# A change to a kernel

A Trainium2 kernel in Tile for eight cores. Each change is traced through the code before it is run; then its result is given, and at the end why.

## The inputs

From the reference program:

~~~python
D_MODEL = 1024
BATCH = 1
SEQ = 512
DEPTH = 2
DEC_BATCH = 1
DEC_SEQ = 512
PAST_LEN = 128
N_META = 16
GRID_W = 64
Q_BLOCK = 128
RMS_EPS = 1e-6
ROPE_THETA = 10000.0
MLA_HEADS = 4
MLA_Q_RANK = 384
MLA_KV_RANK = 256
MLA_NOPE = 128
MLA_ROPE = 64
MLA_V = 128
MLA_QK = MLA_NOPE + MLA_ROPE
CONV_DIM = D_MODEL // 2
CONV_WIDTH = 3
IN0_SPLITS = (MLA_Q_RANK, MLA_KV_RANK, MLA_ROPE, CONV_DIM, CONV_DIM, CONV_DIM)
IN0_DIM = MLA_Q_RANK + MLA_KV_RANK + MLA_ROPE + 3 * CONV_DIM
MIX0_DIM = MLA_HEADS * MLA_V + CONV_DIM
GQA_Q_HEADS = 8
GQA_KV_HEADS = 2
GQA_GROUP = GQA_Q_HEADS // GQA_KV_HEADS
GQA_HEAD_DIM = 128
AXIAL_DIM = GQA_HEAD_DIM // 2
IN1_DIM = (GQA_Q_HEADS + 2 * GQA_KV_HEADS) * GQA_HEAD_DIM
MIX1_DIM = GQA_Q_HEADS * GQA_HEAD_DIM
FFN_HIDDEN = ((8 * D_MODEL + 3 * 256 - 1) // (3 * 256)) * 256
N_EVEN = (DEPTH + 1) // 2
N_ODD = DEPTH // 2
kernel_name = 'hybrid_mla_conv_gqa_axial_encoder'
_drawn_inputs = setup_float32
def setup_float32(seed: int = 0) -> dict:
    key = jax.random.key(0)
    ks = jax.random.split(key, 22)
    def dense(k, shape, fan_in):
        return jax.random.normal(k, shape, jnp.float32) * fan_in ** -0.5
    def gain(k, shape):
        return 1.0 + 0.02 * jax.random.normal(k, shape, jnp.float32)
    return {
        'x_prompt': jax.random.normal(ks[0], (BATCH, SEQ, D_MODEL), jnp.float32),
        'x_sample': jax.random.normal(ks[1], (DEC_BATCH, DEC_SEQ, D_MODEL), jnp.float32),
        'meta_tokens': jax.random.normal(ks[2], (N_META, D_MODEL), jnp.float32),
        'mix_norm_g': gain(ks[3], (DEPTH, D_MODEL)),
        'ffn_norm_g': gain(ks[4], (DEPTH, D_MODEL)),
        'mla_w_in': dense(ks[5], (N_EVEN, D_MODEL, IN0_DIM), D_MODEL),
        'mla_q_a_g': gain(ks[6], (N_EVEN, MLA_Q_RANK)),
        'mla_kv_a_g': gain(ks[7], (N_EVEN, MLA_KV_RANK)),
        'mla_w_uq': dense(ks[8], (N_EVEN, MLA_Q_RANK, MLA_HEADS * MLA_QK), MLA_Q_RANK),
        'mla_w_ukv': dense(ks[9], (N_EVEN, MLA_KV_RANK, MLA_HEADS * (MLA_NOPE + MLA_V)), MLA_KV_RANK),
        'mla_q_g': gain(ks[10], (N_EVEN, MLA_QK)),
        'mla_k_g': gain(ks[11], (N_EVEN, MLA_QK)),
        'conv_w': dense(ks[12], (N_EVEN, CONV_WIDTH, CONV_DIM), CONV_WIDTH),
        'even_w_out': dense(ks[13], (N_EVEN, MIX0_DIM, D_MODEL), MIX0_DIM),
        'gqa_w_qkv': dense(ks[14], (N_ODD, D_MODEL, IN1_DIM), D_MODEL),
        'gqa_q_g': gain(ks[15], (N_ODD, GQA_HEAD_DIM)),
        'gqa_k_g': gain(ks[16], (N_ODD, GQA_HEAD_DIM)),
        'odd_w_out': dense(ks[17], (N_ODD, MIX1_DIM, D_MODEL), MIX1_DIM),
        'ffn_w1': dense(ks[18], (DEPTH, D_MODEL, FFN_HIDDEN), D_MODEL),
        'ffn_w3': dense(ks[19], (DEPTH, D_MODEL, FFN_HIDDEN), D_MODEL),
        'ffn_w2': dense(ks[20], (DEPTH, FFN_HIDDEN, D_MODEL), FFN_HIDDEN),
    }
def setup_float32(seed=0):
    import zlib
    import numpy as np
    out = dict(_drawn_inputs(seed))
    spreads = {}
    factors = {'ffn_norm_g': 3.177,
     'mla_q_a_g': 8.0,
     'mla_kv_a_g': 8.0,
     'mla_q_g': 8.0,
     'mla_k_g': 8.0,
     'gqa_q_g': 24.251,
     'gqa_k_g': 23.796}
    for name, (base, spread) in spreads.items():
        noise = np.random.default_rng([zlib.crc32(name.encode()), seed]).standard_normal(out[name].shape)
        drawn = base * np.exp(spread * noise) if base else spread * noise
        out[name] = jnp.asarray(drawn.astype(out[name].dtype))
    for name, factor in factors.items():
        out[name] = (out[name] * factor).astype(out[name].dtype)
    return out
def setup_inputs():
    return {k: jnp.asarray(v).astype(jnp.bfloat16) for k, v in setup_float32(0).items()}
~~~

## The kernel

This version passes the check below.

~~~python
import numpy as np
import ml_dtypes
from concourse import mybir, bass
from concourse.libnrt import PhysicalAddress, get_dma_mask_from_physical, logical_to_physical_core_id
BF = mybir.dt.bfloat16
F16 = mybir.dt.float16
F32 = mybir.dt.float32
ACT = mybir.ActivationFunctionType
ALU = mybir.AluOpType
AX = mybir.AxisListType
POOL = mybir.EngineType.Pool
EPS = 1e-6
SQ = 0.25
NW = 9
GROUP = [list(range(8))]
ALL = ("core_a", "core_b", "hbm")
def input_shard_spec():
    return {
        "x_prompt": (None, ALL, None),
        "x_sample": (None, ALL, None),
        "meta_tokens": (ALL, None),
        "ffn_w1": (None, None, "hbm"),
        "ffn_w3": (None, None, "hbm"),
        "ffn_w2": (None, "hbm", None),
    }
def _tables():
    def freqs(dim):
        return (np.float32(10000.0) ** (-np.arange(0, dim, 2, dtype=np.float32) / np.float32(dim))).astype(np.float32)
    f = freqs(64)
    p = np.arange(128)
    fr = f[p % 32]
    sign = np.where(p % 64 < 32, -1.0, 1.0).astype(np.float32)
    out = np.zeros((8, 128, 4, 66), np.float32)
    for c in range(8):
        pos = np.concatenate([16 + 64 * c + np.arange(64), 2 * c + np.arange(2)]).astype(np.float32)
        a0 = fr[:, None] * pos[None, :]
        row = np.concatenate([np.full(64, c), np.zeros(2)]).astype(np.float32)
        col = np.concatenate([np.arange(64), np.zeros(2)]).astype(np.float32)
        a1 = np.where(p[:, None] < 64, fr[:, None] * row[None, :], fr[:, None] * col[None, :]).astype(np.float32)
        out[c, :, 0] = np.cos(a0)
        out[c, :, 1] = np.sin(a0) * sign[:, None]
        out[c, :, 2] = np.cos(a1)
        out[c, :, 3] = np.sin(a1) * sign[:, None]
    return out.reshape(8, 128, 4 * 66)
def _consts():
    ident = np.eye(128, dtype=np.float32)
    perm = np.zeros((128, 128), np.float32)
    for i in range(128):
        perm[(i // 64) * 64 + (i % 64 + 32) % 64, i] = 1.0
    return np.concatenate([ident, perm], axis=1)
def pair_send(tc, cc, out_ap, in_ap, sem):
    n = 0
    for arm in tc.SwitchCoreId([POOL], n=128):
        ph = logical_to_physical_core_id(arm.logical ^ 1, 0, trn_type="TRN2")
        pa = PhysicalAddress.from_phys(ph)
        mask = get_dma_mask_from_physical(arm.pa.phys, ph)
        n = bin(mask).count("1")
        cc.remote_dma(out_ap, in_ap, remote_sem=sem, pid=pa.pnc, routing_id=pa.rid, dma_engine_mask=mask)
    return n
def root_send(tc, cc, out, in_ap, sem):
    n = 0
    for arm in tc.SwitchCoreId([POOL], n=128):
        r = arm.logical % 8
        ph = logical_to_physical_core_id(arm.logical - r, 0, trn_type="TRN2")
        pa = PhysicalAddress.from_phys(ph)
        mask = get_dma_mask_from_physical(arm.pa.phys, ph)
        if arm.logical < 8:
            n += bin(mask).count("1")
        cc.remote_dma(out[:, r, :], in_ap, remote_sem=sem, pid=pa.pnc, routing_id=pa.rid, dma_engine_mask=mask)
    return n
def kernel(tc, ins, outs):
    nc = tc.nc
    nc.scalar.preload_act_table_set("natural_log_exp_and_others")
    with (
        tc.sbuf_pool(name="one", bufs=1) as one,
        tc.sbuf_pool(name="wp", bufs=1) as wp,
        tc.sbuf_pool(name="tmp", bufs=2) as tmp,
        tc.psum_pool(name="ps", bufs=1) as ps,
    ):
        Kernel(tc, nc, ins, outs, one, wp, tmp, ps).run()
class Kernel:
    def __init__(self, tc, nc, ins, outs, one, wp, tmp, ps):
        self.tc, self.nc, self.ins, self.outs = tc, nc, ins, outs
        self.one, self.wp, self.tmp, self.ps = one, wp, tmp, ps
        self.wdma = []
        self.depth = 3
        self.flip = 0
    def T(self, name, shape, dt, tag=None, bufs=1):
        return self.one.tile(shape, dt, name=name, tag=tag or name, bufs=bufs)
    def B(self, shape, dt, name):
        return self.tmp.tile(shape, dt, name=name, tag="big", bufs=8)
    def S2(self, dt=F32):
        return self.ps.tile([128, 2, 512 if dt == F32 else 1024], dt, name="pS", tag="S", bufs=2)
    def M(self, dt=F32):
        return self.ps.tile([128, 512 if dt == F32 else 1024], dt, name="pM", tag="M", bufs=4)
    def paced(self, ins):
        self.wdma.append(ins)
        if len(self.wdma) > self.depth:
            self.tc.add_manual_dep(
                ins.ins, self.wdma[-1 - self.depth].ins.name,
                mybir.DependencyInfo(mybir.DependencyClass.Sync, mybir.DependencyReason.DATA), reason="pace",
            )
    def wload(self, name, src, k, width, tag="wc", parts=4):
        bufs = NW if tag == "wc" else 1
        t = self.wp.tile([128, k, width], BF, name=name, tag=tag, bufs=bufs)
        step = (k + parts - 1) // parts
        for a in range(0, k, step):
            b = min(k, a + step)
            self.paced(self.nc.sync.dma_start(out=t[:, a:b, :], in_=src[:, a:b, :]))
        return t
    def wcols(self, name, w2d, c0, c1, **kw):
        v = w2d.rearrange("(k p) n -> p k n", p=128)
        return self.wload(name, v[:, :, c0:c1], w2d.shape[0] // 128, c1 - c0, **kw)
    def load_ffn13(self, l):
        w1, w3 = self.ins["ffn_w1"][l], self.ins["ffn_w3"][l]
        self.w1, self.w3 = [], []
        for i, (a, b) in enumerate([(0, 512), (512, 1024), (1024, 1408)]):
            self.w1.append(self.wcols(f"w1_{l}_{i}", w1, a, b))
            self.w3.append(self.wcols(f"w3_{l}_{i}", w3, a, b))
    def load_ffn2(self, l):
        v = self.ins["ffn_w2"][l].rearrange("(k p) n -> p k n", p=128)
        self.w2 = [self.wload(f"w2_{l}_{i}", v[:, a:b, :], b - a, 1024) for i, (a, b) in enumerate([(0, 4), (4, 8), (8, 11)])]
    def rstd(self, out, ss, n, eps=EPS, mul=1.0):
        self.nc.scalar.activation(out, ss, ACT.Ln, bias=eps / mul ** 2, scale=1.0 / n / mul ** 2)
        self.nc.scalar.activation(out, out, ACT.Exp, scale=-0.5)
    def mm(self, out, lhsT, rhs, start, stop):
        self.nc.tensor.matmul(out, lhsT, rhs, start=bool(start), stop=bool(stop))
    def warm(self, n):
        p = self.M()
        for _ in range(n):
            self.mm(p[:], self.ones[:], self.fill[:], True, True)
    def run(self):
        nc, tc, ins = self.nc, self.tc, self.ins
        T, B, S2, M, mm = self.T, self.B, self.S2, self.M, self.mm
        V, A, G = nc.vector, nc.scalar, nc.gpsimd
        xs = [T(f"x{s}", [66, 1024], BF, f"al{s}") for s in range(2)]
        ident_b = T("identb", [128, 128], BF)
        c16 = T("c16", [128, 256], F16)
        cb = nc.inline_tensor(np.eye(128, dtype=np.float32).astype(ml_dtypes.bfloat16), name="cident")
        cf = nc.inline_tensor(_consts().astype(np.float16), name="cperm")
        ct = nc.inline_tensor(_tables(), name="ctab")
        rows0, rowsA, rowsB = T("rows0", [16, 128], BF), T("rowsA", [9, 128], BF), T("rowsB", [30, 128], BF)
        nc.sync.dma_start(out=xs[0][0:64, :], in_=ins["x_prompt"][0])
        nc.scalar.dma_start(out=ident_b[:], in_=cb[:, :])
        nc.sync.dma_start(out=xs[1][0:64, :], in_=ins["x_sample"][0])
        for s in range(2):
            nc.scalar.dma_start(out=xs[s][64:66, :], in_=ins["meta_tokens"][:, :])
        nc.gpsimd.dma_start(out=rows0[:], in_=ins["mix_norm_g"].rearrange("l (k p) -> (l k) p", p=128))
        win = ins["mla_w_in"][0]
        wlq = self.wcols("wlq", win, 0, 384, tag="wlq", parts=4)
        wlk = self.wcols("wlk", win, 384, 704, tag="wlk", parts=2)
        wuq = self.wload("wuq", ins["mla_w_uq"][0].rearrange("(k p) n -> p k n", p=128), 3, 768, tag="wuq", parts=1)
        wukv = self.wload("wukv", ins["mla_w_ukv"][0].rearrange("(k p) n -> p k n", p=128), 2, 1024, tag="wukv", parts=1)
        wconv = [self.wcols(f"wconv{i}", win, 704 + 512 * i, 1216 + 512 * i) for i in (1, 2, 0)]
        self.depth = 3
        wout0 = [self.wcols(f"wo0_{i}", ins["even_w_out"][0], 512 * i, 512 * i + 512) for i in range(2)]
        self.load_ffn13(0)
        self.load_ffn2(0)
        nc.gpsimd.dma_start(out=rowsA[0:3, :], in_=ins["mla_q_a_g"].rearrange("o (k p) -> (o k) p", p=128))
        nc.gpsimd.dma_start(out=rowsA[3:5, :], in_=ins["mla_kv_a_g"].rearrange("o (k p) -> (o k) p", p=128))
        for i, nm in enumerate(["mla_q_g", "mla_k_g"]):
            nc.gpsimd.dma_start(out=rowsA[5 + 2 * i:6 + 2 * i, :], in_=ins[nm][:, 0:128])
            for j in range(2):
                nc.gpsimd.dma_start(out=rowsA[6 + 2 * i:7 + 2 * i, 64 * j:64 * j + 64], in_=ins[nm][:, 128:192])
        nc.gpsimd.dma_start(out=c16[:], in_=cf[:, :])
        pid_g = nc.gpsimd.partition_id()
        tab = T("tab", [128, 4, 66], F32)
        nc.gpsimd.dma_start(out=tab[:].rearrange("p a b -> p (a b)"), in_=ct[bass.ds(pid_g, 1), :, :].rearrange("o p f -> (o p) f"))
        nc.gpsimd.dma_start(out=rowsB[0:16, :], in_=ins["ffn_norm_g"].rearrange("l (k p) -> (l k) p", p=128))
        nc.gpsimd.dma_start(out=rowsB[16:28, :], in_=ins["conv_w"].rearrange("o j (k p) -> (o j k) p", p=128))
        nc.gpsimd.dma_start(out=rowsB[28:29, :], in_=ins["gqa_q_g"][:, :])
        nc.gpsimd.dma_start(out=rowsB[29:30, :], in_=ins["gqa_k_g"][:, :])
        ones = self.ones = T("ones", [128, 128], BF)
        self.fill = T("fill", [128, 512], BF)
        V.memset(ones[:], 1.0)
        V.memset(self.fill[:], 0.0)
        omask = T("omask", [128, 2, 128], BF)
        V.memset(omask[:], 0.0)
        for i in range(2):
            V.memset(omask[64 * i:64 * i + 64, i, :], 1.0)
        eone = T("eone", [128, 128], BF)
        V.memset(eone[:], 1.5)
        self.ident = c16[:, 0:128]
        perm = c16[:, 128:256]
        self.pbuf = [T(f"pbuf{i}", [128, 640], F16) for i in range(3)]
        self.vk = T("vk", [128, 5, 128], F16)
        for t in self.pbuf:
            G.memset(t[:, 528:640], 0.0)
        G.memset(self.vk[:, 4, :], 0.0)
        sndA = T("sndA", [128, 3, 8, 66], F16, "snd1")
        sndB = T("sndB", [64, 2, 8, 66], F16, "snd2")
        rcvA = T("rcvA", [128, 3, 8, 66], F16)
        rcvB = T("rcvB", [128, 2, 8, 66], F16)
        G.memset(rcvB[64:128], 0.0)
        esnd = T("esnd", [128, 32], F32)
        ercv = T("ercv", [128, 8, 32], F32)
        orcv0 = T("orcv0", [128, 8, 66], F16)
        kvrcv = T("kvrcv", [128, 2, 8, 66], F16)
        qrcv = [T(f"qrcv{i}", [128, 8, 64], F16) for i in range(2)]
        orcv1 = [T(f"orcv1_{i}", [128, 8, 64], F16) for i in range(2)]
        hrcv = [T("hrcv0", [128, 8, 132], F16), T("hrcv1", [128, 8, 128], F16)]
        rrcv = [T("rrcv0", [128, 132], F32), T("rrcv1", [128, 128], F32)]
        prcv0 = [T(f"prcv0_{i}", [128, 4, 132], F16) for i in range(2)]
        cuts = [(0, 384), (384, 768), (768, 1024)]
        prcv1 = [T(f"prcv1_{i}", [128, b - a], F16) for i, (a, b) in enumerate(cuts)]
        frcv = [T(f"frcv{i}", [128, 8, b - a], BF) for i, (a, b) in enumerate(cuts)]
        shared = [rcvA, rcvB, ercv, orcv0, kvrcv, *qrcv, *orcv1, *hrcv, *rrcv, *prcv0, *prcv1, *frcv]
        def bc(ap, n):
            return ap.unsqueeze(1).to_broadcast([ap.shape[0], n, ap.shape[-1]])
        def cols(ap, n):
            return ap.rearrange("p (a c) -> p a c", c=n)
        hT = T("hT", [128, 8, 132], F32, "hres", 2)
        hTs = hT[:].rearrange("p k (s c) -> p k s c", s=2)
        with tc.collective(replica_groups=GROUP, shared_outs=[t[:] for t in shared], sems=24) as cc:
            sem = iter(cc.sems)
            def a2a(dst, src, pat):
                s = next(sem)
                i = cc.remote_dma_broadcast_einops(dst, src, remote_sem=s, rearrange=pat)
                return lambda: cc.wait_inc(s, i, acquire=[dst])
            wp = M()
            xp = [M(BF)[:].rearrange("p (k c) -> p k c", k=8) for s in range(2)]
            gp0 = M(BF)
            with tc.manual_schedule(engines={mybir.EngineType.PE}):
                for n in (6, 1, 2):
                    for _ in range(n):
                        mm(wp[:], ones[:], self.fill[:], True, True)
                    if n == 6 or n == 1:
                        s = 0 if n == 6 else 1
                        for k in range(8):
                            nc.tensor.transpose(xp[s][:, k, 0:66], xs[s][:, 128 * k:128 * k + 128], ident_b[0:66, 0:66])
                        if s == 0:
                            nc.tensor.transpose(gp0[:, 0:16], rows0[:], ident_b[0:16, 0:16])
            gt0 = T("gt0", [128, 16], F32)
            V.tensor_copy(gt0[:], gp0[:, 0:16])
            hi0 = T("hi0", [128, 8, 132], F16, "hn", 3)
            lo0 = T("lo0", [128, 8, 132], F16, "hn", 3)
            sq0 = B([128, 8, 132], BF, "sq0")
            hi0s, lo0s, sq0s = (t[:].rearrange("p k (s c) -> p k s c", s=2) for t in (hi0, lo0, sq0))
            g0b = gt0[:, 0:8].unsqueeze(2).to_broadcast([128, 8, 66])
            for s in range(2):
                V.tensor_tensor(hi0s[:, :, s, :], xp[s][:, :, 0:66], g0b, op=ALU.mult)
                A.activation(sq0s[:, :, s, :], xp[s][:, :, 0:66], ACT.Square)
            f = [B([128, 8, 66], F32, f"f0{s}") for s in range(2)]
            for s in range(2):
                V.tensor_tensor(f[s][:], xp[s][:, :, 0:66], g0b, op=ALU.mult)
                V.tensor_tensor(lo0s[:, :, s, :], f[s][:], hi0s[:, :, s, :], op=ALU.subtract)
                A.copy(hTs[:, :, s, :], xp[s][:, :, 0:66])
            def latent(dst, w, i, m, hx, j, last=2):
                for k in range(8):
                    mm(dst, w[:, k, 128 * i:128 * i + m], hx[:, k, :], i == 0 and j == 0 and k == 0, i == last and j == 1 and k == 7)
            lk, lq = M(), M()
            gA, gB = T("gA", [128, 9], F32), T("gB", [128, 30], F32)
            r0 = T("r0", [128, 132], F32)
            r02 = B([128, 132], F32, "r02")
            cqs = B([128, 3, 132], F32, "cqs")
            sqc = B([128, 3, 132], BF, "sqc")
            cks = B([128, 2, 132], F32, "cks")
            sqk = B([128, 2, 132], BF, "sqk")
            krt = B([64, 132], F32, "krt")
            wq_h = wuq[:].rearrange("p k (h e) -> p k h e", h=4)
            wkv_h = wukv[:].rearrange("p k (h e) -> p k h e", h=4)
            wqr = T("wqr", [128, 3, 4, 64], BF)
            G.tensor_copy(wqr[:], wq_h[:, :, :, 128:192])
            wqr2 = wqr[:].rearrange("p k h e -> p k (h e)")
            cu = T("cu", [128, 4, 2, 70], F16)
            gb = T("gb", [128, 4, 132], F32)
            gcs = T("gcs", [128, 4, 132], F32, "al1")
            krs = T("krs", [128, 132], F16)
            krg = T("krg", [128, 132], F16)
            for t in (krs, krg):
                G.memset(t[64:128, :], 0.0)
            G.memset(cu[:], 0.0)
            pair = lambda t: t[:].rearrange("p (b t) c -> p b (t c)", b=2)
            flat = lambda t, i: t[:, i].rearrange("p r c -> p (r c)")
            nb = lambda ap: ap.rearrange("p (a c) -> p a c", a=2)
            def split(src, nt, g0, name):
                gb = gA[:, g0:g0 + nt].unsqueeze(2).to_broadcast([128, nt, 132])
                hi, lo = T(f"lhi{name}", [128, nt, 132], F16), T(f"llo{name}", [128, nt, 132], F16)
                fg = B([128, nt, 132], F32, "fg")
                V.tensor_tensor(hi[:], src, gb, op=ALU.mult)
                V.tensor_tensor(fg[:], src, gb, op=ALU.mult)
                V.tensor_tensor(lo[:], fg[:], hi[:], op=ALU.subtract)
                return hi, lo
            def up(dst, w, parts, nk):
                n = 0
                for j in range(2):
                    for k in range(nk):
                        mm(dst, w(k), parts[j][:, k, :], n == 0, n == 2 * nk - 1)
                        n += 1
            def conv(part, z, t):
                for k in range(8):
                    mm(z[:, 132 * (t % 2):132 * (t % 2) + 132], wconv[part][:, k, 128 * t:128 * t + 128], hi0[:, k, :], k == 0, k == 7)
            E = mybir.EngineType
            with tc.manual_schedule(engines={E.PE, E.DVE, E.Activation}):
                for i in range(3):
                    latent(lq[:, 132 * i:132 * i + 132], wlq, i, 128, hi0, 0)
                ssx = M()
                for k in range(8):
                    mm(ssx[:, 0:132], ones[:], sq0[:, k, :], k == 0, k == 7)
                self.rstd(r0[:], ssx[:, 0:132], 1024)
                for i in range(3):
                    latent(lq[:, 132 * i:132 * i + 132], wlq, i, 128, lo0, 1)
                gpA = M(BF)
                nc.tensor.transpose(gpA[:, 0:9], rowsA[:], ident_b[0:9, 0:9])
                A.copy(gA[:], gpA[:, 0:9])
                V.tensor_tensor(cqs[:], cols(lq[:, 0:396], 132), bc(r0[:], 3), op=ALU.mult)
                A.activation(sqc[:], cqs[:], ACT.Square)
                qhl = split(cqs[:], 3, 0, "q")
                for j, hx in enumerate((hi0, lo0)):
                    for i in (0, 2, 1):
                        m = 128 if i < 2 else 64
                        latent(lk[0:m, 132 * i:132 * i + 132], wlk, i, m, hx, j, 1)
                V.tensor_tensor(cks[:], cols(lk[:, 0:264], 132), bc(r0[:], 2), op=ALU.mult)
                A.activation(sqk[:], cks[:], ACT.Square)
                V.tensor_tensor(krt[:], lk[0:64, 264:396], r0[0:64, :], op=ALU.mult)
                khl = split(cks[:], 2, 3, "k")
                for t in range(3):
                    mm(ssx[:, 132:264], ones[:], sqc[:, t, :], t == 0, t == 2)
                eq, ek = T("eq", [128, 132], BF), T("ek", [128, 132], BF)
                qrs, qrg = T("qrs", [128, 264], F16), T("qrg", [128, 264], F16)
                rk, sv, wk = (B([128, 132], F32, nm) for nm in ("rk", "sv", "wk"))
                rotk = T("rotk", [64, 132], F32)
                rot = T("rotq", [128, 264], F32, "al3")
                t2, t2k = B([128, 264], F32, "t2"), B([64, 132], F32, "t2k")
                sqn, sqkn = B([128, 2, 264], F16, "sqn"), B([128, 2, 264], F16, "sqkn")
                rq, rkn = B([128, 2, 264], F32, "rq"), B([128, 2, 264], F32, "rkn")
                gpB = M(BF)
                qn, kn = [M()], [M(), M()]
                qn.append(M())
                qp = S2()
                for pr in range(2):
                    up(qp[:, 0, 132 * pr:132 * pr + 132], lambda k: wqr2[:, k, 128 * pr:128 * pr + 128], qhl, 3)
                for t in range(2):
                    mm(ssx[:, 264:396], ones[:], sqk[:, t, :], t == 0, t == 1)
                def nope(raw, w, parts, nk, pr):
                    for h in (2 * pr, 2 * pr + 1):
                        up(raw[pr][:, 132 * (h % 2):132 * (h % 2) + 132], lambda k: w[:, k, h, 0:128], parts, nk)
                nope(qn, wq_h, qhl, 3, 0)
                nc.tensor.transpose(gpB[:, 0:30], rowsB[:], ident_b[0:30, 0:30])
                A.activation(qrg[:], qp[:, 0, 0:264], ACT.Copy, scale=gA[:, 6:7])
                A.activation(qrs[:], qp[:, 0, 0:264], ACT.Square, scale=SQ)
                A.activation(rk[:], ssx[:, 264:396], ACT.Ln, bias=EPS, scale=1.0 / 256)
                A.activation(wk[:], ssx[:, 264:396], ACT.Copy, bias=EPS * SQ * SQ, scale=SQ * SQ / 256)
                A.activation(eq[:], ssx[:, 132:264], ACT.Copy, scale=EPS / 384 * SQ * SQ, bias=0.0)
                A.activation(ek[:], ssx[:, 264:396], ACT.Copy, scale=EPS / 256 * SQ * SQ, bias=0.0)
                A.activation(sv[:], rk[:], ACT.Exp, scale=0.5)
                A.activation(rk[:], rk[:], ACT.Exp, scale=-0.5)
                G.tensor_scalar(krg[0:64, :], krt[:], gA[0:64, 8:9], None, op0=ALU.mult)
                kr2 = B([64, 132], F32, "kr2")
                G.tensor_tensor(kr2[:], krt[:], krt[:], op=ALU.mult)
                G.tensor_tensor(krs[0:64, :], kr2[:], wk[0:64, :], op=ALU.mult)
                mm(qp[:, 1, 264:396], perm, krg[:], True, False)
                mm(qp[:, 1, 0:264], perm, qrg[:], False, True)
                V.tensor_tensor(cols(t2k[:], 66), cols(qp[0:64, 1, 264:396], 66), bc(tab[0:64, 1, :], 2), op=ALU.mult)
                V.tensor_tensor(cols(t2[:], 66), cols(qp[:, 1, 0:264], 66), bc(tab[:, 1, :], 4), op=ALU.mult)
                G.tensor_tensor(cols(rotk[:], 66), cols(krg[0:64, :], 66), bc(tab[0:64, 0, :], 2), op=ALU.mult)
                G.tensor_tensor(rotk[:], rotk[:], t2k[:], op=ALU.add)
                G.tensor_tensor(rotk[:], rotk[:], sv[0:64, :], op=ALU.mult)
                G.tensor_tensor(cols(rot[:], 66), cols(qrg[:], 66), bc(tab[:, 0, :], 4), op=ALU.mult)
                V.tensor_tensor(rot[:], rot[:], t2[:], op=ALU.add)
                G.tensor_tensor(r02[:], r0[:], r0[:], op=ALU.mult)
                nope(kn, wkv_h, khl, 2, 0)
                nope(kn, wkv_h, khl, 2, 1)
                nope(qn, wq_h, qhl, 3, 1)
                A.activation(sqn[:, 0], qn[0][:, 0:264], ACT.Square, scale=SQ)
                A.copy(gB[:], gpB[:, 0:30])
                for pr in range(2):
                    A.activation(sqkn[:, pr], kn[pr][:, 0:264], ACT.Square, scale=SQ)
                A.activation(sqn[:, 1], qn[1][:, 0:264], ACT.Square, scale=SQ)
                ssk = S2()
                for pr in range(2):
                    for hh in range(2):
                        c = slice(132 * hh, 132 * hh + 132)
                        mm(ssk[:, pr, c], ones[:], sqkn[:, pr, c], True, False)
                        mm(ssk[:, pr, c], ones[:], krs[:], False, False)
                        mm(ssk[:, pr, c], eone[:], ek[:], False, True)
                self.rstd(rkn[:], ssk[:, :, 0:264], 192 * SQ * SQ, EPS * EPS)
                ssq = S2()
                for pr in range(2):
                    for hh in range(2):
                        c = slice(132 * hh, 132 * hh + 132)
                        mm(ssq[:, pr, c], ones[:], sqn[:, pr, c], True, False)
                        mm(ssq[:, pr, c], omask[:, hh, :], qrs[:, 132 * pr:132 * pr + 132], False, False)
                        mm(ssq[:, pr, c], eone[:], eq[:], False, True)
                self.rstd(rq[:], ssq[:, :, 0:264], 192 * SQ * SQ, EPS * EPS, 192 ** -0.5)
                vn = S2()
                for h in range(4):
                    up(vn[:, h // 2, 132 * (h % 2):132 * (h % 2) + 132], lambda k: wkv_h[:, k, h, 128:256], khl, 2)
                for pr in range(2):
                    c = slice(264 * pr, 264 * pr + 264)
                    V.scalar_tensor_tensor(flat(sndA, 1)[:, c], kn[pr][:, 0:264], gA[:, 7:8], rkn[:, pr, :], op0=ALU.mult, op1=ALU.mult)
                    G.tensor_tensor(cols(flat(sndB, 1)[:, c], 132), bc(rotk[:], 2), cols(rkn[0:64, pr, :], 132), op=ALU.mult)
                V.tensor_tensor(flat(sndA, 2).rearrange("p (b h c) -> p b h c", b=2, h=2), vn[:, :, 0:264].rearrange("p b (h c) -> p b h c", h=2),
                                rk[:].unsqueeze(1).unsqueeze(1).to_broadcast([128, 2, 2, 132]), op=ALU.mult)
                for pr in range(2):
                    c = slice(264 * pr, 264 * pr + 264)
                    V.scalar_tensor_tensor(flat(sndA, 0)[:, c], qn[pr][:, 0:264], gA[:, 5:6], rq[:, pr, :], op0=ALU.mult, op1=ALU.mult)
                sBq = sndB[:, 0].rearrange("p (pr hh s) c -> p pr hh (s c)", pr=2, hh=2)
                for hh in range(2):
                    q = slice(64 * hh, 64 * hh + 64)
                    (G, V)[hh].tensor_tensor(sBq[:, :, hh, :], nb(rot[q, :]), rq[q, :, 132 * hh:132 * hh + 132], op=ALU.mult)
                gw = T("gw", [128, 12], F32)
                V.tensor_copy(gw[:], gB[:, 16:28])
                wB = a2a(rcvB[0:64], sndB[:], "R p f S c -> S p f R c")
                wA = a2a(rcvA[:], sndA[:], "R p f S c -> S p f R c")
                z0 = S2()
                for t in range(4):
                    conv(0, z0[:, t // 2], t)
                V.tensor_tensor(gcs[:].rearrange("p (b t) c -> p b t c", b=2), z0[:, :, 0:264].rearrange("p b (t c) -> p b t c", t=2),
                                r02[:].unsqueeze(1).unsqueeze(1).to_broadcast([128, 2, 2, 132]), op=ALU.mult)
                z1 = [M(), M()]
                for b in range(2):
                    for t in (2 * b, 2 * b + 1):
                        conv(1, z1[b], t)
                    c4 = cu[:, 2 * b:2 * b + 2]
                    z4 = z1[b][:, 0:264].rearrange("p (t s c) -> p t s c", t=2, s=2)
                    g4 = gcs[:, 2 * b:2 * b + 2, :].rearrange("p t (s c) -> p t s c", s=2)
                    V.tensor_tensor(c4[:, :, :, 1:65], z4[:, :, :, 0:64], g4[:, :, :, 0:64], op=ALU.mult)
                    V.tensor_tensor(c4[:, :, :, 67:69], z4[:, :, :, 64:66], g4[:, :, :, 64:66], op=ALU.mult)
            dg01 = T("dg01", [128, 2, 4, 128], BF, "al0")
            dg = [dg01[:, 0], dg01[:, 1], T("dg2", [128, 4, 128], BF)]
            for j in range(3):
                G.tensor_tensor(dg[j][:], bc(self.ident, 4), gw[:, 4 * j:4 * j + 4].unsqueeze(2).to_broadcast([128, 4, 128]), op=ALU.mult)
            z2 = []
            def conv2(half):
                z2.append(M())
                for t in (2 * half, 2 * half + 1):
                    conv(2, z2[half], t)
            def gate(b):
                V.tensor_tensor(gb[:, 2 * b:2 * b + 2, :], cols(z2[b][:, 0:264], 132), bc(r0[:], 2), op=ALU.mult)
            conv2(0)
            gate(0)
            ev = esnd[:].rearrange("p (t s e) -> p t s e", t=4, s=2)
            for e, pos in enumerate((1, 64, 67, 68)):
                G.tensor_copy(ev[:, :, :, e], cu[:, :, :, pos])
            s3 = next(sem)
            i3 = cc.remote_dma_broadcast_einops(ercv[:], esnd[:], remote_sem=s3, repeat="R p f -> S p R f")
            wA()
            wB()
            yc = T("yc", [128, 4, 132], F16)
            def conv_tail():
                cc.wait_inc(s3, i3, acquire=[ercv[:]])
                evp = T("evp", [128, 10, 4, 2, 4], F32, "al2")
                G.memset(evp[:], 0.0)
                G.tensor_copy(evp[:, 1:9].rearrange("p r t s e -> p r (t s e)"), ercv[:])
                G.tensor_copy(evp[:, 0, :, :, 1], evp[:, 8, :, :, 3])
                G.tensor_copy(evp[:, 9, :, :, 2], evp[:, 1, :, :, 0])
                for (off, src), pos in zip(((0, 1), (2, 0), (0, 3), (2, 2)), (0, 65, 66, 69)):
                    G.tensor_copy(cu[:, :, :, pos], evp[:, bass.ds(pid_g + off, 1), :, :, src].rearrange("p o t s -> p (o t) s"))
            conv_tail()
            yp = []
            def conv_pe():
                for b in range(2):
                    yp.append(M())
                    for i in range(2):
                        t = 2 * b + i
                        for j in range(3):
                            mm(yp[b][:, 136 * i:136 * i + 136], dg[j][:, t, :], cu[:, t, :, j:j + 68], j == 0, j == 2)
            def conv_out():
                y4 = yc[:].rearrange("p t (s c) -> p t s c", s=2)
                g4 = gb[:].rearrange("p t (s c) -> p t s c", s=2)
                for b in range(2):
                    y = yp[b][:, 0:272].rearrange("p (t s c) -> p t s c", t=2, s=2)
                    t = slice(2 * b, 2 * b + 2)
                    V.tensor_tensor(y4[:, t, :, 0:64], y[:, :, :, 0:64], g4[:, t, :, 0:64], op=ALU.mult)
                    V.tensor_tensor(y4[:, t, :, 64:66], y[:, :, :, 66:68], g4[:, t, :, 64:66], op=ALU.mult)
            osnd0 = T("osnd0", [128, 528], F16, "osnd")
            fl = lambda t, i: t[:, i].rearrange("p r c -> p (r c)")
            wo = []
            def out0(last):
                if last:
                    wo.append(a2a(orcv0[:], osnd0[:].rearrange("p (s c) -> p s c", s=8), "R p S c -> S p R c"))
            self.attention("a0", [([fl(rcvA, 0)], fl(rcvA, 1)), ([fl(rcvB, 0)], fl(rcvB, 1))], fl(rcvA, 2), 528, osnd0, 5, lambda g: out0(True), {"fill": lambda: conv2(1), 0: lambda: gate(1), 2: conv_pe, 4: conv_out})
            h1 = T("h1", [128, 8, 132], F32, "hres", 2)
            hg = T("hg0", [128, 8, 132], F16, "hn", 3)
            sqh = B([128, 8, 132], BF, "sqh")
            pj = [M(), M(), M()]
            where = lambda o: pj[o // 3][:, 132 * (o % 3):132 * (o % 3) + 132]
            for k in range(4, 8):
                for o in range(8):
                    mm(where(o), wout0[o // 4][:, k, 128 * (o % 4):128 * (o % 4) + 128], yc[:, k - 4, :], k == 4 and o % 3 == 0, False)
            wo[0]()
            for o0, o1 in ((0, 3), (3, 6), (6, 8)):
                for o in range(o0, o1):
                    for h in range(4):
                        mm(where(o), wout0[o // 4][:, h, 128 * (o % 4):128 * (o % 4) + 128], fl2(orcv0, h), False, h == 3 and o == o1 - 1)
                pv = cols(pj[o0 // 3][:, 0:132 * (o1 - o0)], 132)
                self.land(h1, hT[:, o0:o1, :], pv, hg, sqh, gB[:, 0:8], o0, o1, 132)
            w2 = self.w2
            g = self.ffn_hidden(cc, sem, hg, sqh, hrcv[0], rrcv[0], 132)
            psnd = [T(f"psnd0_{i}", [128, 4, 132], F16, f"al{i + 2}") for i in range(2)]
            waits = []
            for half in range(2):
                for b in range(2):
                    p = M()
                    self.ffn_tiles(p, b, half, g["P"], w2)
                    A.copy(psnd[half][:, 2 * b:2 * b + 2, :], cols(p[:, 0:264], 132))
                s5 = next(sem)
                i5 = pair_send(tc, cc, prcv0[half][:], psnd[half][:], s5)
                waits.append((s5, i5, prcv0[half]))
            wqkv = [self.wcols(f"wqkv{i}", ins["gqa_w_qkv"][0], 512 * i, 512 * i + 512) for i in (2, 0, 1)]
            wout1 = [self.wcols(f"wo1_{i}", ins["odd_w_out"][0], 512 * i, 512 * i + 512) for i in range(2)]
            self.load_ffn13(1)
            self.load_ffn2(1)
            h1b = T("h1b", [128, 8, 132], F32, "hres", 2)
            hq = T("hg1", [128, 8, 132], F16, "hn", 3)
            sqb = B([128, 8, 132], BF, "sqb")
            for half in range(2):
                s5, i5, pr = waits[half]
                cc.wait_inc(s5, i5, acquire=[pr[:]])
                sl = slice(4 * half, 4 * half + 4)
                G.tensor_tensor(h1[:, sl, :], h1[:, sl, :], pr[:], op=ALU.add)
            for half in range(2):
                for b in range(2):
                    p = M()
                    self.ffn_tiles(p, b, half, g["O"], w2)
                    o0 = 4 * half + 2 * b
                    self.land(h1b, h1[:, o0:o0 + 2, :], cols(p[:, 0:264], 132), hq, sqb, gt0[:, 8:16], o0, o0 + 2, 132)
            kvsnd = T("kvsnd", [128, 2, 8, 66], F16, "snd1")
            qsnd2 = T("qsnd", [128, 2, 8, 64], F16, "snd2")
            qsnd = [qsnd2[:, a] for a in range(2)]
            hqs = hq[:].rearrange("p k (s c) -> p k s c", s=2)
            r1 = B([128, 132], F32, "r1")
            e1 = T("e1", [128, 132], BF)
            e1q = e1[:].rearrange("p (s c) -> p s c", s=2)
            q4 = [t.rearrange("p (v j s) c -> p v j (s c)", v=2, j=2) for t in qsnd]
            kv6 = kvsnd[:].rearrange("p f (v j s) c -> p f j v (s c)", v=2, j=2)
            def head_a(raw, n, cw, grow):
                gq = B([128, 512], F16, "hg1")
                A.activation(gq[:, 0:n], raw, ACT.Copy, scale=gB[:, grow:grow + 1])
                sq = B([128, 512], F16, "hs1")
                A.activation(sq[:, 0:n], raw, ACT.Square, scale=SQ)
                a = B([128, 512], F32, "ha1")
                G.tensor_tensor(cols(a[:, 0:n], cw), cols(gq[:, 0:n], cw), bc(tab[:, 2, 0:cw], n // cw), op=ALU.mult)
                return gq, sq, a
            def head_b(h, n, cw, mul, out, shape):
                gq, sq, a = h
                pp = S2()
                mm(pp[:, 0, 0:n], perm, gq[:, 0:n], True, True)
                mm(pp[:, 1, 0:n], ones[:], sq[:, 0:n], True, False)
                ne = n // (2 * cw)
                for i in range(ne):
                    mm(pp[:, 1, 2 * cw * i:2 * cw * (i + 1)], ones[:], e1q[:, :, 0:cw], False, i == ne - 1)
                r = B([128, 512], F32, "hr1")
                self.rstd(r[:, 0:n], pp[:, 1, 0:n], 128 * SQ * SQ, EPS * EPS, mul)
                b = B([128, 512], F32, "hb1")
                V.tensor_tensor(cols(b[:, 0:n], cw), cols(pp[:, 0, 0:n], cw), bc(tab[:, 3, 0:cw], n // cw), op=ALU.mult)
                V.tensor_tensor(a[:, 0:n], a[:, 0:n], b[:, 0:n], op=ALU.add)
                shp = lambda ap: ap.rearrange(shape[0], **shape[1])
                V.tensor_tensor(out, shp(a[:, 0:n]), shp(r[:, 0:n]), op=ALU.mult)
            E = mybir.EngineType
            with tc.manual_schedule(engines={E.PE, E.DVE, E.Activation}):
                kv = [M(), M()]
                for x in range(2):
                    for k in range(8):
                        for i in range(2):
                            mm(kv[x][:, 132 * i:132 * i + 132], wqkv[0][:, k, 256 * x + 128 * i:256 * x + 128 * i + 128], hq[:, k, :],
                               k == 0 and i == 0, k == 7 and i == 1)
                units = [(head_a(kv[0][:, 0:264], 264, 66, 29), 264, 66, 1.0, kv6[:, 0, 0], ("p (v x) -> p v x", dict(v=2)))]
                ssx = M()
                for k in range(8):
                    mm(ssx[:, 0:132], ones[:], sqb[:, k, :], k == 0, k == 7)
                A.activation(e1[:], ssx[:, 0:132], ACT.Copy, scale=EPS / 1024 * SQ * SQ, bias=0.0)
                self.rstd(r1[:], ssx[:, 0:132], 1024)
                for u in range(4):
                    a, v = u // 2, u % 2
                    raw = M()
                    for j in range(2):
                        for k in range(8):
                            c = 256 * j + 128 * a
                            mm(raw[:, 128 * j:128 * j + 128], wqkv[1 + v][:, k, c:c + 128], hqs[:, k, :, 0:64], k == 0, k == 7)
                    if u == 0:
                        V.tensor_tensor(kv6[:, 1, 0], cols(kv[1][:, 0:264], 132), bc(r1[:], 2), op=ALU.mult)
                        G.tensor_copy(kv6[:, 1, 1], kv6[:, 1, 0])
                    units.append((head_a(raw[:, 0:256], 256, 64, 28), 256, 64, 128 ** -0.5, q4[a][:, v], ("p (j x) -> p j x", dict(j=2))))
                    head_b(*units[u])
                    if u == 0:
                        G.tensor_copy(kv6[:, 0, 1], kv6[:, 0, 0])
                        wkv = a2a(kvrcv[:], kvsnd[:], "R p f S c -> S p f R c")
                    if u == 2:
                        wq = [a2a(qrcv[0][:], qsnd[0], "R p S c -> S p R c")]
                self.warm(3)
                head_b(*units[4])
                self.warm(8)
            wkv()
            wq[0]()
            wq.append(a2a(qrcv[1][:], qsnd[1], "R p S c -> S p R c"))
            wq[1]()
            osnd1 = T("osnd1", [128, 2, 512], F16, "osnd")
            wo = []
            def out1(gi):
                wo.append(a2a(orcv1[gi][:], osnd1[:, gi].rearrange("p (s c) -> p s c", s=8), "R p S c -> S p R c"))
            self.attention("a1", [([q[:].rearrange("p r c -> p (r c)") for q in qrcv], fl(kvrcv, 0))], fl(kvrcv, 1), 1024,
                           osnd1[:].rearrange("p a b -> p (a b)"), 4, out1, {})
            h2 = T("h2", [128, 8, 128], F32, "hres", 2)
            hf = T("hf", [128, 8, 128], F16, "hn", 3)
            sqf = B([128, 8, 128], BF, "sqf")
            h1v = h1b[:].rearrange("p k (s c) -> p k s c", s=2)
            pj = [M(), M(), M(), M()]
            for gi in range(2):
                wo[gi]()
                for o in range(8):
                    for vj in range(4):
                        h = 2 * vj + gi
                        mm(pj[o // 2][:, 128 * (o % 2):128 * (o % 2) + 128], wout1[o // 4][:, h, 128 * (o % 4):128 * (o % 4) + 128],
                           orcv1[gi][:, 2 * vj:2 * vj + 2, :].rearrange("p r c -> p (r c)"), gi == 0 and vj == 0 and o % 2 == 0, gi == 1 and vj == 3 and o % 2 == 1)
                    if gi == 1 and o % 2:
                        o0 = o - 1
                        pv = pj[o // 2][:, 0:256].rearrange("p (o s c) -> p o s c", o=2, s=2)
                        self.land(h2, h1v[:, o0:o + 1, :, 0:64], pv, hf, sqf, gB[:, 8:16], o0, o + 1, 128)
            hi = T("h2hi", [128, 8, 128], F16, "hn", 3)
            lo = T("h2lo", [128, 8, 128], F16, "hn", 3)
            G.tensor_copy(hi[:], h2[:])
            G.tensor_tensor(lo[:], h2[:], hi[:], op=ALU.subtract)
            g = self.ffn_hidden(cc, sem, hf, sqf, hrcv[1], rrcv[1], 128)
            def down(which, i):
                a, b = cuts[i]
                p = M()
                for j in range(11):
                    mm(p[:, 0:b - a], g[which][:, j, :], self.w2[j // 4][:, j % 4, a:b], j == 0, which == "P" and j == 10)
                if which == "P":
                    ps = T(f"psnd1_{i}", [128, b - a], F16)
                    A.copy(ps[:], p[:, 0:b - a])
                    s9 = next(sem)
                    i9 = pair_send(tc, cc, prcv1[i][:], ps[:], s9)
                    waits1[i] = (s9, i9)
                else:
                    n = (b - a) // 128
                    for k in range(n):
                        for m, part in enumerate((hi, lo)):
                            mm(p[:, 128 * k:128 * k + 128], part[:, a // 128 + k, :], self.ident, False, m == 1 and k == n - 1)
                    cc.wait_inc(*waits1[i], acquire=[prcv1[i][:]])
                    fs = T(f"fsnd{i}", [128, b - a], BF)
                    V.tensor_tensor(fs[:], p[:, 0:b - a], prcv1[i][:], op=ALU.add)
                    s10 = next(sem)
                    i10 = root_send(tc, cc, frcv[i], fs[:], s10)
                    stores.append((i, s10, i10))
            waits1, stores = {}, []
            for which, i in (("P", 0), ("P", 1), ("O", 0), ("O", 1), ("P", 2), ("O", 2)):
                down(which, i)
            pid_s = nc.partition_id(engines=[mybir.EngineType.SP, mybir.EngineType.Pool])
            with tc.If(pid_s == 0):
                for i, s10, i10 in stores:
                    a, b = cuts[i]
                    cc.wait_inc(s10, i10, acquire=[frcv[i][:]])
                    for s in range(2):
                        o = self.outs[s][0].rearrange("(r t) n -> t r n", r=8)
                        nc.sync.dma_start(out=o[:, :, a:b], in_=frcv[i][64 * s:64 * s + 64])
    def land(self, h, res, pv, hg, sq, gain, o0, o1, N):
        nc = self.nc
        hv = h[:, o0:o1, :]
        if len(pv.shape) == 4:
            nc.vector.tensor_tensor(hv.rearrange("p o (s c) -> p o s c", s=2), res, pv, op=ALU.add)
        else:
            nc.vector.tensor_tensor(hv, res, pv, op=ALU.add)
        nc.vector.tensor_tensor(hg[:, o0:o1, :], hv, gain[:, o0:o1].unsqueeze(2).to_broadcast([128, o1 - o0, N]), op=ALU.mult)
        nc.scalar.activation(sq[:, o0:o1, :], hv, ACT.Square)
    def ffn_hidden(self, cc, sem, hg, sq, hr, rr, N):
        nc, mm = self.nc, self.mm
        s1, s2 = next(sem), next(sem)
        i1 = pair_send(self.tc, cc, hr[:], hg[:], s1)
        groups = [(0, 3), (3, 6), (6, 9), (9, 11)] if N > 128 else [(0, 4), (4, 8), (8, 11)]
        gs = {who: self.T(f"g{who}_{N}", [128, 11, N], F16, f"g{who}") for who in "OP"}
        r = {"O": self.T(f"rO_{N}", [128, N], F32, "rO"), "P": rr}
        src = {"O": hg, "P": hr}
        for gi, (a, b) in enumerate(groups):
            for who in ("OP" if gi == 0 else "PO"):
                if gi == 0 and who == "P":
                    cc.wait_inc(s1, i1, acquire=[hr[:]])
                    cc.wait_inc(s2, i2, acquire=[rr[:]])
                p = [self.M(), self.M()]
                n = (b - a) * N
                first = gi == 0 and who == "O"
                for x, w in enumerate((self.w1, self.w3)):
                    idx = [(i, k) for k in range(8) for i in range(a, b)] if first and x == 0 else [(i, k) for i in range(a, b) for k in range(8)]
                    for i, k in idx:
                        mm(p[x][:, N * (i - a):N * (i - a) + N], w[i // 4][:, k, 128 * (i % 4):128 * (i % 4) + 128], src[who][:, k, :], k == 0 and (i == a or not (first and x == 0)), k == 7 and (i == b - 1 or not (first and x == 0)))
                    if first and x == 0:
                        ss = self.S2()
                        for k in range(8):
                            mm(ss[:, 0, 0:N], self.ones[:], sq[:, k, :], k == 0, k == 7)
                        self.rstd(r["O"][:], ss[:, 0, 0:N], 1024)
                        i2 = pair_send(self.tc, cc, rr[:], r["O"][:], s2)
                rb = r[who][:].unsqueeze(1).to_broadcast([128, b - a, N])
                v = lambda ap: ap.rearrange("p (a c) -> p a c", c=N)
                u, s, t = (self.B([128, 512], F32, nm) for nm in ("fu", "fs", "ft"))
                nc.vector.tensor_tensor(v(u[:, 0:n]), v(p[0][:, 0:n]), rb, op=ALU.mult)
                si = nc.scalar.activation(s[:, 0:n], u[:, 0:n], ACT.Silu)
                nc.vector.tensor_tensor(v(t[:, 0:n]), v(p[1][:, 0:n]), rb, op=ALU.mult)
                nc.vector.tensor_tensor(gs[who][:, a:b, :].rearrange("p a b -> p (a b)"), s[:, 0:n], t[:, 0:n], op=ALU.mult)
        pl = nc.scalar.preload_act_table_set("natural_log_exp_and_others")
        self.tc.add_manual_dep(pl.ins, si.ins.name, mybir.DependencyInfo(mybir.DependencyClass.NoSync, mybir.DependencyReason.DATA),
                               reason="table")
        return gs
    def ffn_tiles(self, p, b, half, g, w2):
        for i in range(2):
            c = 512 * half + 256 * b + 128 * i
            for j in range(11):
                self.mm(p[:, 132 * i:132 * i + 132], w2[j // 4][:, j % 4, c:c + 128], g[:, j, :], j == 0, j == 10)
    def attention(self, name, qk, vT, nq, osnd, per, done, hooks):
        nc, mm = self.nc, self.mm
        V, A = nc.vector, nc.scalar
        vk = self.vk
        nt = (nq + 127) // 128
        st, op = {}, {}
        width = lambda t: min(128, nq - 128 * t)
        def scores(t):
            n = width(t)
            S = self.S2()
            for j in range(2):
                for i, (q, k) in enumerate(qk):
                    mm(S[0:n, j, 0:264], q[t // 4 if len(q) > 1 else 0][:, 128 * (t % 4 if len(q) > 1 else t):][:, 0:n], k[:, 264 * j:264 * j + 264], i == 0, i == len(qk) - 1)
            st[t] = S
        def maxes(t):
            n = width(t)
            S = st[t]
            m = self.tmp.tile([128, 4], F32, name="st", tag="st", bufs=6)
            V.tensor_reduce(m[0:n, 1:2], S[0:n, :, 0:264], axis=AX.XY, op=ALU.max, negate=True)
            st[t] = (S, m)
        def exps(t):
            n = width(t)
            S, m = st[t]
            Pt = self.pbuf[t % 3]
            A.activation(Pt[0:n, 0:528].rearrange("p (a b) -> p a b", a=2), S[0:n, :, 0:264], ACT.Exp, bias=m[0:n, 1:2],
                         accum_out=m[0:n, 2:3])
            st[t] = (m, Pt)
        def norm(t):
            n = width(t)
            m, Pt = st[t]
            V.reciprocal(m[0:n, 3:4], m[0:n, 2:3])
            V.tensor_scalar(Pt[0:n, 0:528], Pt[0:n, 0:528], m[0:n, 3:4], None, op0=ALU.mult)
        def transp(t):
            n = width(t)
            m, Pt = st[t]
            tp = self.M(F16)
            for kt in range(5):
                nc.tensor.transpose(tp[:, 128 * kt:128 * kt + n], Pt[0:n, 128 * kt:128 * kt + 128], self.ident[0:n, 0:n])
            st[t] = tp
        def copy(t):
            n = width(t)
            tp = st[t][:].rearrange("p (k q) -> p k q", k=8)
            pT = self.B([128, 5, 128], F16, "pT")
            if t % 2 and nt == 8:
                V.tensor_copy(pT[:, :, 0:n], tp[:, 0:5, 0:n])
            else:
                A.copy(pT[:, :, 0:n], tp[:, 0:5, 0:n])
            st[t] = pT
        def values(t):
            n = width(t)
            pT = st.pop(t)
            b, o0 = t // 2, 128 * (t % 2)
            if b not in op:
                op[b] = self.M()
            for kt in range(5):
                mm(op[b][:, o0:o0 + n], vk[:, kt, :], pT[:, kt, 0:n], kt == 0, kt == 4)
            if t % 2 or t == nt - 1:
                A.copy(osnd[:, 256 * b:256 * b + o0 + n], op[b][:, 0:o0 + n])
            if t % per == per - 1 or t == nt - 1:
                done(t // per)
        E = mybir.EngineType
        with self.tc.manual_schedule(engines={E.PE, E.DVE, E.Activation}):
            scores(0)
            scores(1)
            maxes(0)
            exps(0)
            vp = self.M(F16)
            for t in range(5):
                n = 128 if t < 4 else 16
                nc.tensor.transpose(vp[0:n, 128 * t:128 * t + 128], vT[:, 128 * t:128 * t + n], self.ident)
            maxes(1)
            exps(1)
            V.tensor_copy(vk[:, 0:4, :], vp[:, 0:512].rearrange("p (k q) -> p k q", k=4))
            V.tensor_copy(vk[0:16, 4, :], vp[0:16, 512:640])
            if "fill" in hooks:
                hooks["fill"]()
            else:
                self.warm(4)
            for t in range(nt):
                norm(t)
                if t == 0:
                    transp(t)
                if t + 2 < nt:
                    scores(t + 2)
                if t:
                    transp(t)
                if f"p{t}" in hooks:
                    hooks[f"p{t}"]()
                copy(t)
                if t == 0 and 0 in hooks:
                    hooks[0]()
                if t + 2 < nt:
                    maxes(t + 2)
                    exps(t + 2)
                if t > 0:
                    values(t - 1)
                    if t in hooks:
                        hooks[t]()
            values(nt - 1)
def fl2(t, h):
    return t[:, 2 * h:2 * h + 2, :].rearrange("p r c -> p (r c)")
~~~

## The check

Each version is built for the chip and then run in the instruction-level simulator with its race detector on. The run must end, and the outputs must be finite and agree with the reference within bounds. A version can fail by a data race, a semaphore race, a deadlock, NaN or inf, wrong values, a read of memory that it has not written, or a refusal by the build. The simulator fills memory that was never written with NaN and refuses most reads of bytes that still belong to an earlier tile. Tile gives a tile its slot at its first write; tiles of one tag take their slots in the order in which the code first writes them, while other ready work may be reordered; a deadlock over slots is found when the kernel is built.

## Change 1, to the kernel above

~~~diff
--- before.py
+++ after.py
@@ -724,11 +724,13 @@
             A.activation(Pt[0:n, 0:528].rearrange("p (a b) -> p a b", a=2), S[0:n, :, 0:264], ACT.Exp, bias=m[0:n, 1:2],
                          accum_out=m[0:n, 2:3])
             st[t] = (m, Pt)
-        def norm(t):
+        def recip(t):
             n = width(t)
             m, Pt = st[t]
-            V.reciprocal(m[0:n, 3:4], m[0:n, 2:3])
-            V.tensor_scalar(Pt[0:n, 0:528], Pt[0:n, 0:528], m[0:n, 3:4], None, op0=ALU.mult)
+            r = self.tmp.tile([128, 1], F16, name="sr", tag="sr", bufs=4)
+            with nc.allow_low_precision(reason="one rounding of a softmax row's factor to fp16"):
+                V.reciprocal(r[0:n], m[0:n, 2:3])
+            rs[t] = r
         def transp(t):
             n = width(t)
             m, Pt = st[t]
@@ -740,7 +742,7 @@
             n = width(t)
             tp = st[t][:].rearrange("p (k q) -> p k q", k=8)
             pT = self.B([128, 5, 128], F16, "pT")
-            if t % 2 and nt == 8:
+            if t % 2:
                 V.tensor_copy(pT[:, :, 0:n], tp[:, 0:5, 0:n])
             else:
                 A.copy(pT[:, :, 0:n], tp[:, 0:5, 0:n])
@@ -750,13 +752,24 @@
             pT = st.pop(t)
             b, o0 = t // 2, 128 * (t % 2)
             if b not in op:
-                op[b] = self.M()
+                o = self.M()
+                op[b] = (o, self.M()) if b == (nt - 1) // 2 else (o, o[:, 256:512])
+            o, rb = op[b]
+            end = t % 2 or t == nt - 1
+            mm(rb[:, o0:o0 + n], rs[t][0:n].to_broadcast([n, 128]), self.ident[0:n, 0:n], True, True)
+            r = self.B([128, 256], F32, "rb") if end else None
+            last = b == (nt - 1) // 2
+            if end and last:
+                A.copy(r[:, 0:o0 + n], rb[:, 0:o0 + n])
             for kt in range(5):
-                mm(op[b][:, o0:o0 + n], vk[:, kt, :], pT[:, kt, 0:n], kt == 0, kt == 4)
-            if t % 2 or t == nt - 1:
-                A.copy(osnd[:, 256 * b:256 * b + o0 + n], op[b][:, 0:o0 + n])
+                mm(o[:, o0:o0 + n], vk[:, kt, :], pT[:, kt, 0:n], kt == 0, kt == 4)
+            if end and not last:
+                A.copy(r[:, 0:o0 + n], rb[:, 0:o0 + n])
+            if end:
+                V.tensor_tensor(osnd[:, 256 * b:256 * b + o0 + n], o[:, 0:o0 + n], r[:, 0:o0 + n], op=ALU.mult)
             if t % per == per - 1 or t == nt - 1:
                 done(t // per)
+        rs = {}
         E = mybir.EngineType
         with self.tc.manual_schedule(engines={E.PE, E.DVE, E.Activation}):
             scores(0)
@@ -776,20 +789,15 @@
             else:
                 self.warm(4)
             for t in range(nt):
-                norm(t)
-                if t == 0:
-                    transp(t)
                 if t + 2 < nt:
                     scores(t + 2)
-                if t:
-                    transp(t)
-                if f"p{t}" in hooks:
-                    hooks[f"p{t}"]()
+                    maxes(t + 2)
+                recip(t)
+                transp(t)
                 copy(t)
                 if t == 0 and 0 in hooks:
                     hooks[0]()
                 if t + 2 < nt:
-                    maxes(t + 2)
                     exps(t + 2)
                 if t > 0:
                     values(t - 1)
~~~

### Trace

1. The hunks, in order.
 - `norm` becomes `recip`. The scaling of `Pt` is gone, and a new tile `r` [128,1] F16, tag "sr", bufs 4, is stored in `rs[t]`.
 - `copy` now uses VectorE for every odd t, so also when nt is 5.
 - `values` now has `op[b]` as a pair `(o, rb)`. It adds one broadcast matmul per t, an ACT copy of `rb` into a "big" tile `r`, and a VectorE multiply into `osnd`. The last b takes two M banks.
 - `rs = {}` is created.
 - The loop now runs scores and `maxes(t+2)`, then recip, transp and copy, the hook, exps and values. The `p{t}` hooks are removed.

2. Is the arithmetic still softmax? `Pt` now holds exp(S−max), and `m[0:n, 2:3]` holds its row sum. `mm(rb[:, o0:o0 + n], rs[t][0:n].to_broadcast([n, 128]), self.ident[0:n, 0:n], True, True)` computes lhsT.T @ rhs. Element (p,q) is the sum over k of r[k]·I[k,q], which is r[q], the same on every partition p. `o[p,q]` is sum over keys of v·P, so the column factor r[q] is the right one, and the multiply gives the former result.

3. Precision. The maximum is subtracted, so the sum lies between about 1 and 528 and r between 0.0019 and 1, all normal fp16. One rounding of about 2^-11 replaces the rounding of each normalised `Pt` element. The unnormalised `Pt` is at most 1 and `o` is fp32. The build's low-precision check is met by `nc.allow_low_precision(...)`, which wraps exactly the reciprocal. No wrong value follows.

4. Operand legality.
 - The stationary operand is [n,128] with column step 0 in F16, and the moving operand is F16 [n,n]. The Trainium skill's TensorE page puts the fast-load column step between −1023 and 1024, so 0 lies inside. Dim 0 still steps one row.
 - For t=4 of a0, n=16, K=16 and the output is [128,16].
 - The VectorE multiply has one PSUM input (`o`) and one SBUF input (`r`), and its output is SBUF.
 - A.copy reads PSUM and writes SBUF.

5. Does sharing one bank between `o` and `rb` spoil an accumulation? `rb = o[:, 256:512]` for all but the last b, and M is [128,512] F32, one 2 KiB bank. The Trainium skill's PSUM page says a `first_mm` clears the bits of the whole bank, not the data.
 - values(0): rb[0:128] is written with start; then kt=0 starts o[0:128] and kt=1..4 accumulate. No other PE instruction of the region lies between them, since PE is in a `manual_schedule`.
 - values(1): the start on rb[128:256] clears bits, but o[0:128] is finished. kt=0 starts o[128:256] and kt=1..4 add.
 - Every group completes before the next start. The question closes on program order of PE.

6. Bank collision. For b not last, `A.copy(r..., rb...)` stands after the kt loop; it reads the bank that PE wrote, so Tile orders it by bank. VectorE then reads `o` of the same bank but needs `r`, which ACT writes, so the two reads are ordered. For the last b, `A.copy` may run while PE writes `o`, and there `op[b] = (o, self.M())` gives a different bank. In a1, values(6) writes half of rb and the copy waits until t=7 has written the other half, giving columns 0:256. In a0, b=2 covers 16 columns only.

7. M slots (4), a0, nt=5.
 - Before the loop: `vp`, then z2[1] by the fill hook.
 - t=0: tp0; copy(0) frees it, and the hook gate(1) frees z2[1].
 - t=1: tp1, then op0.
 - t=2: tp2; values(1) ends op0; the hook takes yp0 and yp1.
 - t=3: tp3 with yp0 and yp1 is three; op1 follows.
 - t=4: tp4 with yp0, yp1 and op1 makes four, tp3 having been freed by copy(3). values(3) ends op1, and conv_out frees both yp.
 - values(4): two banks, all others free.
 - a1: at t=7, tp7 is copied, then nothing conflicts; op3 took its two banks in values(6), at t=7, with op2 ended in values(5), at t=6.
 The first write is `rb` before `o`, which Tile follows. No slot waits on a later instruction.

8. S slots (2). scores(t+2) takes the slot of t, whose last reader exps(t) ran in iteration t−2 or before the loop. scores(2) now precedes transp(0), but waits only for exps(0). maxes(t+2) precedes recip(t) on VectorE and waits on that scores; recip(t) waits on exps(t), which is earlier on ACT. ACT's exps(t+2) needs maxes(t+2), earlier on VectorE. There is no cycle.

9. `pbuf[t % 3]`: exps(2) writes pbuf[2] first; exps(3), at t=1, overwrites pbuf[0], last read by transp(0). exps(7) overwrites pbuf[1], last read by transp(4), earlier. Columns 528:640 keep the zeros from `G.memset(t[:, 528:640], 0.0)`.

10. Names and state. recip and transp both read `st[t]` as `(m, Pt)`, which exps set; recip runs before transp replaces it by `tp`. `rs` is assigned before the block, so the closures find it. rs[t] is written at t and read in values(t), one iteration later: two live, four slots. `m` dies in recip. No hook table passes a key "p…", so dropping that call loses nothing.

11. "big" slots (8): pT(t−1), pT(t) and one `r` of 1024 bytes, within the slot size of 2112. Rows and columns read from `r` are those A.copy wrote.

12. `done`: a0 calls at t=4 and a1 at t=3 and t=7, each after the VectorE write of the needed osnd columns. Tile's dependency covers the remote broadcast, and semaphore counts do not change.

13. SBUF space looks close, so bytes per partition:
 - wp: 9·8192 + 6144 + 5120 + 4608 + 4096 = 93696.
 - tmp: 8·2112 + 6·16 = 16992.
 - one: 101428 in all, of which frcv is 16384, hres 8448, hn 6336, the g tiles 5808, the other tiles taken likewise with shared tags at their largest.
 The total is 212116. Padding to 32 bytes adds about 428, giving 212544. The new tag adds 4·32 = 128, giving 212672 against about 212,800. It fits by about 150 bytes; what the builder itself places is not printed, so a small doubt remains.

14. Weighing. No race, cycle or stale read was found, and the products are equal to the former ones. The riskiest new access is the ACT read of `rb` next to PE writes of `o`; `op[b] = (o, self.M()) if b == (nt - 1) // 2` separates the banks where the copy comes early, and elsewhere the copy follows the matmuls. The remaining doubts are the narrow SBUF margin and the builder's view of the step-0 stationary operand. The forecast is that the version will pass.

Verdict before the run: it passes the check (chance of passing: 84 in 100).

### Result

The version passed the check.

## Why change 1 passed

A near version deadlocked:

~~~text
concourse.bass_interp.DeadlockException: Deadlock detected!
Tile w2_0_1_192 (needed by I-193, InstDMACopy from kernel.py::109) is waiting for a slot of tag 'wc' of pool 'wp' (bufs=9); all of that tag's slots are held by w1_0_0_157, w1_0_1_167, w1_0_2_177, w2_0_0_187, w3_0_0_162, w3_0_1_172, w3_0_2_182, wo0_0_147, wo0_1_152.
Tile pM_895 (needed by I-896, InstMatmult from kernel.py::739) is waiting for a slot of tag 'M' of pool 'ps' (bufs=4); all of that tag's slots are held by pM_861, pM_868, pM_885, pM_886.
If the tiles on a line above must be live at the same time, raise bufs= for their tag or give some of them another tag.
[cut]
~~~

From that version to this one:

~~~diff
--- before.py
+++ after.py
@@ -753,13 +753,17 @@
             b, o0 = t // 2, 128 * (t % 2)
             if b not in op:
-                op[b] = (self.M(), self.M())
+                o = self.M()
+                op[b] = (o, self.M()) if b == (nt - 1) // 2 else (o, o[:, 256:512])
             o, rb = op[b]
             end = t % 2 or t == nt - 1
             mm(rb[:, o0:o0 + n], rs[t][0:n].to_broadcast([n, 128]), self.ident[0:n, 0:n], True, True)
-            if end:
-                r = self.B([128, 256], F32, "rb")
+            r = self.B([128, 256], F32, "rb") if end else None
+            last = b == (nt - 1) // 2
+            if end and last:
                 A.copy(r[:, 0:o0 + n], rb[:, 0:o0 + n])
             for kt in range(5):
                 mm(o[:, o0:o0 + n], vk[:, kt, :], pT[:, kt, 0:n], kt == 0, kt == 4)
+            if end and not last:
+                A.copy(r[:, 0:o0 + n], rb[:, 0:o0 + n])
             if end:
                 V.tensor_tensor(osnd[:, 256 * b:256 * b + o0 + n], o[:, 0:o0 + n], r[:, 0:o0 + n], op=ALU.mult)
~~~

The rule comes from the code and the near version's message: tag 'M' has four slots, and every bank live at one moment must fit in them. The tightest point is a0 at t=4. `conv_pe`, run at t=2, leaves two `yp` banks that only `conv_out` reads, after values(3). op[1], opened by values(2) at t=3, stays live until the same values(3). `transp(4)` comes earlier and needs a bank.

In the near version `op[b] = (self.M(), self.M())` makes that two plus two held. Its message shows this: by the line numbers of the hunk at 742, line 739 is the `nc.tensor.transpose` of `transp`, and after pM_886 the six matmuls of values(2) and the tile and reciprocal of recip(4) bring the ids to 895. So pM_895 is tp4, with pM_861 and pM_868 the two `yp` banks (one tile id and six matmuls apart) and pM_885, pM_886 the op[1] pair. PE is scheduled manually, so values(3) cannot overtake. The 'wc' line is likely a consequence: its nine holders are weights used only after a0.

Here `(o, o[:, 256:512])` keeps op[1] to one bank, so two plus one plus tp4 is four. The last b takes two banks in values(4), after `conv_out`. Sharing is sound because each group in `o` finishes before the next start, and the copy of `rb` follows the kt loop where the bank is shared.

The trace in hindsight. The forecast was right. Step 7 decided it: its count at t=4, "tp4 with yp0, yp1 and op1 makes four", is the point where the near version held four before tp4. The space sum in step 13 recounts to 212116, 428 of padding, 128 for "sr", and about 150 bytes spare. The pass settles that margin, for which the trace kept a small doubt about unprinted builder space, and that the builder takes the step-0 stationary operand from step 14. It settles nothing about the chip, where this was not run.

To carry over. When a change adds PSUM tiles inside a software-pipelined loop with hooks, count the live slots of the tag at the iteration where a hook's tiles outlive an open accumulator, and check that the next transpose still finds a slot before either is released in program order.
